# A change to a kernel

A Trainium2 kernel in Tile. Each change is traced through the code before it is run; then its result is given, and at the end why.

## The inputs

From the reference program:

~~~python
D_MODEL = 1024
BATCH = 1
SEQ = 256
DEPTH = 1
EPS = 1e-6
D_RNN = D_MODEL
RNN_BLOCKS = 8
RNN_BW = D_RNN // RNN_BLOCKS
CONV_W = 4
LRU_C = 8.0
N_HEADS = 8
HEAD_DIM = 128
D_ATT = N_HEADS * HEAD_DIM
MOBA_BLOCK = 256
MOBA_TOPK = 3
Q_CHUNK = 16
ROPE_DIMS = HEAD_DIM // 4
ROPE_THETA = 500000.0
N_BRANCH = 2
D_BRANCH = D_MODEL
D_IN = 2 * D_RNN + 3 * D_ATT + N_BRANCH * D_MODEL
N_EXPERTS = 32
TOP_K = 4
D_FF = D_MODEL
SWIGLU_LIMIT = 7.0
SWIGLU_ALPHA = 1.702
EXPERT_ROWS = 256
kernel_name = 'hybrid_rglru_moba_moe_adaln'
_drawn_inputs = setup_inputs
def setup_inputs(seed: int = 0) -> dict:
    key = jax.random.key(seed)
    ks = jax.random.split(key, 32)
    f32 = jnp.float32
    L = DEPTH
    def nrm(k, shape, scale):
        return jax.random.normal(k, shape, f32) * scale
    u = jax.random.uniform(ks[13], (L, D_RNN), f32, 0.9, 0.999)
    a0 = u ** (1.0 / LRU_C)
    return {
        'x': nrm(ks[0], (BATCH, SEQ, D_MODEL), 1.0),
        'c': nrm(ks[1], (BATCH, D_MODEL), 1.0),
        'positions': jnp.tile(jnp.arange(SEQ, dtype=jnp.int32)[None, :], (BATCH, 1)),
        'ada_w': nrm(ks[2], (L, D_MODEL, 6 * D_MODEL), 0.5 * D_MODEL ** -0.5),
        'ada_b': nrm(ks[3], (L, 6 * D_MODEL), 0.01),
        'norm1_g': 1.0 + nrm(ks[4], (L, D_MODEL), 0.02),
        'norm2_g': 1.0 + nrm(ks[5], (L, D_MODEL), 0.02),
        'w_in': nrm(ks[6], (L, D_MODEL, D_IN), D_MODEL ** -0.5),
        'conv_w': nrm(ks[7], (L, CONV_W, D_RNN), CONV_W ** -0.5),
        'conv_b': nrm(ks[8], (L, D_RNN), 0.01),
        'w_rg_a': nrm(ks[9], (L, RNN_BLOCKS, RNN_BW, RNN_BW), RNN_BW ** -0.5),
        'b_rg_a': nrm(ks[10], (L, D_RNN), 0.01),
        'w_rg_x': nrm(ks[11], (L, RNN_BLOCKS, RNN_BW, RNN_BW), RNN_BW ** -0.5),
        'b_rg_x': nrm(ks[12], (L, D_RNN), 0.01),
        'lru_lambda': jnp.log(a0) - jnp.log1p(-a0),
        'q_norm_g': 1.0 + nrm(ks[14], (L, HEAD_DIM), 0.02),
        'k_norm_g': 1.0 + nrm(ks[15], (L, HEAD_DIM), 0.02),
        'b_gate': nrm(ks[16], (L, N_BRANCH, D_MODEL), 0.01),
        'w_branch': nrm(ks[17], (L, N_BRANCH, D_BRANCH, D_MODEL), D_BRANCH ** -0.5),
        'w_out': nrm(ks[18], (L, D_MODEL, D_MODEL), D_MODEL ** -0.5),
        'w_router': nrm(ks[19], (L, D_MODEL, N_EXPERTS), D_MODEL ** -0.5),
        'b_router': nrm(ks[20], (L, N_EXPERTS), 0.01),
        'w_up': nrm(ks[21], (L, N_EXPERTS, D_MODEL, 2 * D_FF), D_MODEL ** -0.5),
        'b_up': nrm(ks[22], (L, N_EXPERTS, 2 * D_FF), 0.01),
        'w_down': nrm(ks[23], (L, N_EXPERTS, D_FF, D_MODEL), D_FF ** -0.5),
        'b_down': nrm(ks[24], (L, N_EXPERTS, D_MODEL), 0.01),
    }
def setup_inputs(seed=0):
    import zlib
    import numpy as np
    out = dict(_drawn_inputs(seed))
    spreads = {}
    factors = {'ada_b': 3.302,
     'norm1_g': 8.0,
     'norm2_g': 13.838,
     'conv_b': 5.976,
     'b_rg_a': 46.395,
     'b_rg_x': 40.402,
     'q_norm_g': 8.0,
     'k_norm_g': 8.0,
     'b_gate': 35.416,
     'b_router': 33.352,
     'b_up': 55.957,
     'b_down': 200.0}
    for name, (base, spread) in spreads.items():
        noise = np.random.default_rng([zlib.crc32(name.encode()), seed]).standard_normal(out[name].shape)
        drawn = base * np.exp(spread * noise) if base else spread * noise
        out[name] = __import__('jax').numpy.asarray(drawn.astype(out[name].dtype))
    for name, factor in factors.items():
        out[name] = (out[name] * factor).astype(out[name].dtype)
    return out
~~~

## The kernel

This version passes the check below. Parts that the changes do not touch are left out, as marked.

~~~python
from contextlib import ExitStack
import concourse.bass as bass
import concourse.tile as tile
from concourse import mybir
F32 = mybir.dt.float32
F32R = mybir.dt.float32r
BF16 = mybir.dt.bfloat16
I32 = mybir.dt.int32
AF = mybir.ActivationFunctionType
ALU = mybir.AluOpType
AX = mybir.AxisListType
ET = mybir.EngineType
PSUM = bass.MemoryType.PSUM
P = 128
D = 1024
S = 256
NT = S // P
KB = D // P
NH = 8
# ... lines 20 to 24 left out
NEG = -1e30
RING_A = 3
SM = {}
_o = 0
for _n, _w in (("c", 8), ("n1", 8), ("n2", 8), ("adab", 32), ("convw", 32), ("convb", 8),
               ("brga", 8), ("brgx", 8), ("lam", 8), ("bgate", 16)):
    SM[_n] = (_o, _o + _w)
    _o += _w
SMW = _o
RV = {}
_o = 0
for _n, _w in (("qg", 128), ("kg", 128), ("brouter", 32), ("freq", 16)):
    RV[_n] = (_o, _o + _w)
    _o += _w
RVW = _o
class Timed:
    RATE = {"act": (0.10, 0.00083), "dve": (0.07, 0.00104), "pool": (0.12, 0.0023), "pe": (0.0, 0.000427)}
    def __init__(self, engine, clock, name):
        self.engine, self.clock, self.name = engine, clock, name
    def __getattr__(self, op):
        f = getattr(self.engine, op)
# ... lines 46 to 56 stand in the diff
            return f(*args, **kw)
        return call
def body(ctx, tc, x, smalls, rowv, pos, ada, w_in, w_rg, w_br, w_out, w_router, adab,
         w_up, b_up, w_down, b_down, out, dump=None):
    nc = tc.nc
    clock = {"pe": 0.0, "act": 0.0, "dve": 0.0, "pool": 0.0}
    V, A = Timed(nc.vector, clock, "dve"), Timed(nc.scalar, clock, "act")
    G, T = Timed(nc.gpsimd, clock, "pool"), Timed(nc.tensor, clock, "pe")
# ... lines 65 to 74 stand in the diff
    sm = const.tile([P, SMW], F32, name="sm")
    nc.sync.dma_start(sm, smalls)
    x_sb = const.tile([P, NT, D], F32, name="x_sb")
    for t in range(NT):
        nc.sync.dma_start(x_sb[:, t, :], x[t * P:(t + 1) * P, :])
    rv = const.tile([P, RVW], F32, name="rv")
    def smc(n, i=None):
        a, b = SM[n]
        return sm[:, a:b] if i is None else sm[:, a + i:a + i + 1]
    def col(w, n):
        return const.tile([P, w], F32, name=n)
    jp = const.tile([P, P], F32, name="jp")
    G.iota(jp, pattern=[[1, P]], base=0, channel_multiplier=-1, allow_small_or_imprecise_dtypes=True)
    ident = const.tile([P, P], F32, name="ident")
    V.tensor_scalar(ident, jp, 0.0, None, op0=ALU.is_equal)
    mhalf = const.tile([P, 16], F32, name="mhalf")
    V.memset(mhalf, -0.5)
    def rsqrt_mean(out_, ss, n):
        w = out_.shape[-1]
        V.tensor_scalar(out_, ss, 1.0 / n, EPS, op0=ALU.mult, op1=ALU.add)
        G.tensor_tensor(out_, out_, mhalf[:, :w], op=ALU.pow)
    silc = col(8, "silc")
    A.activation(silc, smc("c"), AF.Tanh, scale=0.5)
    V.scalar_tensor_tensor(silc, silc, 1.0, smc("c"), op0=ALU.add, op1=ALU.mult)
    silb = const.tile([P, KB, 32], F32, name="silb")
    V.tensor_scalar(silb, silc.unsqueeze(2).to_broadcast([P, KB, 32]), 0.5, None, op0=ALU.mult)
    fl, f1, f2, fa, fps = ExitStack(), ExitStack(), ExitStack(), ExitStack(), ExitStack()
    frL = fl.enter_context(tc.tile_pool(name="frL", bufs=1))
    fr1 = f1.enter_context(tc.tile_pool(name="fr1", bufs=1, side="right"))
    early = fa.enter_context(tc.tile_pool(name="early", bufs=2, side="right"))
    psf = fps.enter_context(tc.tile_pool(name="psf", bufs=2, space=PSUM))
    def w4(name, shape=None, dt=F32):
        return frL.tile(shape or [P, 1024], dt, tag="w4", name=name, bufs=6)
    def w2(name, shape, dt=F32):
        return frL.tile(shape, dt, tag="w2", name=name, bufs=8)
    def mm_ps():
        return psf.tile([P, 4, 256], F32, tag="mm", name="mm", bufs=2)
    def tp_ps():
        return psf.tile([P, 512], F32, tag="tp", name="tp", bufs=2)
    def rg_ps():
        return psf.tile([P, 512], F32, tag="rg", name="rg", bufs=2)
# ... lines 116 to 126 stand in the diff
    at = [0]
    def prefetch(n=1):
        for _ in range(n):
# ... lines 130 to 136 stand in the diff
    nc.sync.dma_start(rv, bass.AP(tensor=rowv.tensor, offset=rowv.offset, ap=[[0, P], [1, RVW]]))
    for g in range(2):
        nc.sync.dma_start(wrg[g], w_rg[g])
    r1 = col(NT, "r1")
    ss1 = col(NT, "ss1")
    xh = [w4(f"xh{t}") for t in range(NT)]
    xhT = [w4("xhT", [P, 4, S]) for h in range(2)]
    for t in range(NT):
        A.activation(xh[t], x_sb[:, t, :], AF.Square, accum_out=ss1[:, t:t + 1])
        rsqrt_mean(r1[:, t:t + 1], ss1[:, t:t + 1], D)
        V.tensor_scalar(xh[t], x_sb[:, t, :], r1[:, t:t + 1], None, op0=ALU.mult)
        for h in range(2):
            tp = tp_ps()
            for j in range(4):
                k = 4 * h + j
                T.transpose(tp[:, j * P:(j + 1) * P], xh[t][:, k * P:(k + 1) * P], ident)
# ... lines 153 to 173 stand in the diff
        c = 2 * (i % 4)
        V.scalar_tensor_tensor(A_[:, c:c + 2], m[:, 2:4], 1.0, smc(gn)[:, c:c + 2], op0=ALU.add, op1=ALU.mult)
    def shift(part, k):
        c = 16 * part + 4 * (k // 2) + k % 2
        return mods[:, c:c + 1]
    h1h = fr1.tile([P, KB, S], F32R, name="h1h")
    h1l = fr1.tile([P, KB, S], F32R, name="h1l")
    h1 = [(h1h[:, k, :], h1l[:, k, :]) for k in range(KB)]
    def make_h1(k):
        hk = w2("hk", [P, S])
        A.activation(hk, xhT[k // 4][:, k % 4, :], AF.Identity, scale=A1[:, k:k + 1], bias=shift(0, k))
        V.tensor_copy(h1[k][0], hk)
        V.tensor_tensor(h1[k][1], hk, h1[k][0].bitcast(F32), op=ALU.subtract)
    def split(piece):
        hi = frL.tile([P, 512], F32R, tag="whi", name="whi", bufs=3)
        lo = frL.tile([P, 512], F32R, tag="wlo", name="wlo", bufs=3)
        acopy(hi, piece)
        V.tensor_tensor(lo, piece, hi.bitcast(F32), op=ALU.subtract)
        return hi, lo
    def tstep(ps, w, hl, k):
        (hi, lo), (wh, wl) = hl, w
        for b in range(4):
            c = slice(b * P, (b + 1) * P)
            first = k == 0 and b % 2 == 0
            T.matmul(ps[:, b, :], wh[:, c], hi, start=first, stop=False, skip_group_check=True)
            T.matmul(ps[:, b, :], wh[:, c], lo, start=False, stop=False, skip_group_check=True)
            T.matmul(ps[:, b, :], wl[:, c], hi, start=False, stop=k == KB - 1, skip_group_check=True)
    def rstep(ps, w, hl, k):
        (hi, lo), (wh, wl) = hl, w
        for t in range(NT):
            c = slice(t * P, (t + 1) * P)
            T.matmul(ps[:, t, :], hi[:, c], wh, start=k == 0, stop=False)
            T.matmul(ps[:, t, :], hi[:, c], wl, start=False, stop=False)
            T.matmul(ps[:, t, :], lo[:, c], wh, start=False, stop=k == KB - 1)
    side = []
    step = [0]
    def spawn(gen, lag=0, front=False):
        side.insert(0 if front else len(side), [gen, step[0] + lag])
    def run_one(ent):
        try:
            lag = next(ent[0])
        except StopIteration:
            side.remove(ent)
            return True
        if lag == "E":
            side.remove(ent)
            side.append(ent)
        ent[1] = step[0] + (lag if isinstance(lag, int) else 1)
        return lag != "W"
    def pump(force=0):
        for ent in list(side):
            late = max(clock["act"], clock["dve"]) - clock["pe"]
            if late > SLACK and force <= 0:
                break
# ... lines 228 to 233 stand in the diff
    def require(*evs):
        while not all(ev in ready for ev in evs):
            assert side, evs
            step[0] += 1
            pump(2)
    def drain():
        while side:
            step[0] += 1
            pump(9)
    LA = 2
    SLACK = 1.0
    class Group:
        def __init__(self, key, kind, hl, ks=range(KB), end=None, ps=None, last=True, need=None, pre=None):
            self.need, self.pre = need or (lambda k: ()), pre or (lambda k: ())
            self.key, self.kind, self.hl, self.ks, self.end, self.ps, self.last = key, kind, hl, list(ks), end, ps, last
    def run_groups(groups):
        steps = [(g, k) for g in groups for k in g.ks]
        ws = {}
        def emit_split(i):
            if i < len(steps):
                g, k = steps[i]
                require(*g.pre(k))
                gr_ = grans[g.key]
                ws[i] = split(gr_[:, k * 512:(k + 1) * 512])
                if g.last and k == g.ks[-1]:
                    grans.pop(g.key)
                    prefetch()
        m = min(clock.values())
        for c in clock:
            clock[c] = m
        for i in range(LA):
            emit_split(i)
        for i, (g, k) in enumerate(steps):
            emit_split(i + LA)
            if k == g.ks[0]:
                if g.ps is None:
                    g.ps = mm_ps()
                g.v = g.ps if g.kind == "t" else g.ps.rearrange("p (t a) b -> p t (a b)", t=NT)
            require(*g.need(k))
            hl = g.hl(k) if callable(g.hl) else g.hl[k]
            (tstep if g.kind == "t" else rstep)(g.v, ws.pop(i), hl, k)
            step[0] += 1
# ... lines 276 to 284 stand in the diff
    px0, px1 = mm_ps(), mm_ps()
    X0, X1 = ("i", 0), ("i", 1)
    identb = const.tile([P, P], BF16, name="identb")
    maskb = const.tile([P, P], BF16, name="maskb")
    trib = const.tile([P, P], BF16, name="trib")
    onesb = const.tile([P, P], BF16, name="onesb")
    sel = const.tile([96, NE], BF16, name="sel")
    iota = const.tile([P, CAP], F32, name="iota")
    rsel = const.tile([P, P], F32, name="rsel")
    ang = const.tile([P, NT, HALF], F32, name="ang")
    posf = col(NT, "posf")
    cos2 = const.tile([P, NT, 2, HALF], F32, name="cos2")
    sin2 = const.tile([P, NT, 2, HALF], F32, name="sin2")
    rr = const.tile([P, 2, NT, HALF], F32, name="rr")
    kk = const.tile([P, NT, HALF], F32, name="kk")
    sp2, spm4 = col(8, "sp2"), col(8, "spm4")
    t0, t1, t2 = col(8, "t0"), col(8, "t1"), col(8, "t2")
    hba, hbx, hbg = col(8, "hba"), col(8, "hbx"), col(16, "hbg")
    def prep():
        fr = rv[:, RV["freq"][0]:RV["freq"][1]]
# ... lines 305 to 339 left out
            V.scalar_tensor_tensor(r_, kk, -C2, r_, op0=ALU.mult, op1=ALU.add)
            V.scalar_tensor_tensor(r_, kk, -C3, r_, op0=ALU.mult, op1=ALU.add)
            if i:
                V.tensor_scalar(r_, r_, 1.5707963267948966, None, op0=ALU.add)
            V.tensor_scalar(r_, r_, PI, -PI, op0=ALU.min, op1=ALU.max)
            yield
        for i, dst in enumerate((sin2, cos2)):
            A.activation(dst[:, :, 1, :], rr[:, i], AF.Sin)
            G.tensor_scalar(dst[:, :, 0, :], dst[:, :, 1, :], float(2 * i - 1), None, op0=ALU.mult)
        G.tensor_copy(identb, ident)
        V.tensor_scalar(maskb, jp, 0.0, NEG, op0=ALU.is_gt, op1=ALU.mult)
        V.tensor_scalar(trib, jp, 0.0, None, op0=ALU.is_gt)
        yield
        G.memset(onesb, 1.0)
        for i in range(3):
            G.tensor_copy(sel[32 * i:32 * i + 32, :], identb[32 * i:32 * i + 32, 32 * i:32 * i + 32])
        G.iota(iota, pattern=[[1, CAP]], base=0, channel_multiplier=0, allow_small_or_imprecise_dtypes=True)
        G.memset(rsel, 0.0)
        for q in range(4):
            G.memset(rsel[32 * q:32 * q + (1 if q else 2), :], 1.0)
# ... lines 360 to 376 stand in the diff
    fa.close()
    fr2 = f2.enter_context(tc.tile_pool(name="fr2", bufs=1, side="right", reuse_waits="tile"))
    def e4(name, shape=None, dt=F32):
        return fr2.tile(shape or [P, 1024], dt, tag="e4", name=name, bufs=4)
    hrnn = [fr2.tile([P, 4, S], F32, tag=f"yr{g}", name=f"hrnn{g}") for g in range(2)]
    yr = [None, None]
    v_sb = fr2.tile([P, NT, D], F32, name="v_sb")
    qT = frL.tile([P, NH, S], F32, tag="qT", name="qT")
    kT = frL.tile([P, NH, S], F32, tag="kT", name="kT")
    def rnn(g, ps):
        xr = w4("xr", [P, 4, S])
        acopy(xr[:, :2], ps[:, :2])
        V.tensor_copy(xr[:, 2:], ps[:, 2:])
        yield "E"
        xc = w4("xc", [P, 4, S])
        for b in range(4):
            n = 4 * g + b
            A.activation(xc[:, b, :], xr[:, b, :], AF.Identity, scale=smc("convw", n), bias=smc("convb", n))
            for i in range(1, 4):
                V.scalar_tensor_tensor(xc[:, b, i:], xr[:, b, :S - i], smc("convw", 8 * i + n), xc[:, b, i:],
                                       op0=ALU.mult, op1=ALU.add)
            yield
        thx = e4("thx", [P, 4, S])
        s_ = e4("s_", [P, 4, S])
# ... lines 401 to 412 stand in the diff
            yield
        V.scalar_tensor_tensor(a_, a_, 1.0, s_, op0=ALU.add, op1=ALU.mult)
        A.activation(s_, s_, AF.Sqrt)
        yield
        V.tensor_scalar(a_, a_, -1.0, 1.0, op0=ALU.mult, op1=ALU.add)
        yield
        V.scalar_tensor_tensor(thx, thx, 1.0, xc, op0=ALU.add, op1=ALU.mult)
        yield
        V.scalar_tensor_tensor(s_, a_, 1.0, s_, op0=ALU.add, op1=ALU.mult)
        V.memset(s_[:, :, 0:1], 1.0)
        yield
        V.scalar_tensor_tensor(thx, thx, 0.5, s_, op0=ALU.mult, op1=ALU.mult)
        yield
        for b in range(4):
            V.tensor_tensor_scan(hrnn[g][:, b, :], a_[:, b, :], thx[:, b, :], 0.0, op0=ALU.mult, op1=ALU.add)
            if b % 2:
                yield
        ready.add(("hrnn", g))
    def qk_norm(n, gname, dst, ps):
        rows = [w2("qrow", [P, 4, HD]) for t in range(NT)]
# ... lines 433 to 435 left out
            pv = ps[:, t, :].rearrange("p (h d) -> p h d", d=HD)
            V.tensor_copy(rows[t], pv)
            sq = w2("sq", [P, 4, HD])
            for j in range(4):
                A.activation(sq[:, j, :], pv[:, j, :], AF.Square, accum_out=ssq[:, t, j:j + 1])
            yield "E" if t else 1
        rsqrt_mean(rq.rearrange("p t h -> p (t h)"), ssq.rearrange("p t h -> p (t h)"), HD)
        yield 2
        gr_ = rv[:, RV[gname][0]:RV[gname][1]]
        for t in range(NT):
            V.tensor_tensor(rows[t], rows[t], rq[:, t, :].unsqueeze(2).to_broadcast([P, 4, HD]), op=ALU.mult)
            V.tensor_tensor(rows[t], rows[t], gr_.unsqueeze(1).to_broadcast([P, 4, HD]), op=ALU.mult)
            ro = w2("ro", [P, 2, 4, 2 * HALF])
            c2 = cos2[:, t].rearrange("p a b -> p (a b)").unsqueeze(1).to_broadcast([P, 4, 2 * HALF])
            G.tensor_tensor(ro[:, 0], rows[t][:, :, :2 * HALF], c2, op=ALU.mult)
            for hf in range(2):
                s2 = sin2[:, t, hf, :].unsqueeze(1).to_broadcast([P, 4, HALF])
                G.tensor_tensor(ro[:, 1, :, hf * HALF:(hf + 1) * HALF],
                                rows[t][:, :, (1 - hf) * HALF:(2 - hf) * HALF], s2, op=ALU.mult)
            G.tensor_tensor(rows[t][:, :, :2 * HALF], ro[:, 0], ro[:, 1], op=ALU.add)
# ... lines 456 to 464 stand in the diff
    def take_v(n, ps):
        ready.add(("v", n))
        for t in range(NT):
            (V.tensor_copy if t else acopy)(v_sb[:, t, 512 * n:512 * n + 512], ps[:, t, :])
        yield
    scale = HD ** -0.5
    ya = []
    def attend(hp):
        yield from wait(("qg", hp // 2), ("kg", hp // 2), ("v", hp // 2), "prep")
# ... lines 474 to 480 stand in the diff
            sm_ = frL.tile([P, 2], F32, tag="smx", name="smx", bufs=3)
            for i in range(2):
                h = 2 * hp + i
# ... lines 484 to 492 stand in the diff
            V.reciprocal(sm_, sm_)
            for i in range(2):
                V.tensor_scalar(pr[:, i, :L], pr[:, i, :L], sm_[:, i:i + 1], None, op0=ALU.mult)
# ... lines 496 to 516 stand in the diff
            yield
    def gelu_mul(g, ps):
        gr_ = w4("gr", [P, 4, S])
        tt = w4("tt", [P, 4, S])
        acopy(gr_, ps)
        yield "E"
        A.activation(tt, gr_, AF.Square)
        yield
# ... lines 525 to 530 stand in the diff
        yield
        yield from wait(("hrnn", g))
        V.scalar_tensor_tensor(tt, tt, 0.5, hrnn[g], op0=ALU.mult, op1=ALU.mult)
        hi = fr2.tile([P, 4, S], F32R, tag=f"yr{g}", name=f"yrh{g}")
        lo = fr2.tile([P, 4, S], F32R, tag=f"yrl{g}", name=f"yrl{g}")
        yr[g] = (hi, lo)
        acopy(hi, tt)
        yield
        V.tensor_tensor(lo, tt, hi.bitcast(F32), op=ALU.subtract)
        ready.add(("yr", g))
        yield
    g_rows = {}
# ... lines 543 to 566 stand in the diff
        c = n // NE
        b0 = w2("b0", [P, 512])[:n]
        bp = frL.tile([P, 3, 512], BF16, tag="w4", name="bp", bufs=6)[:n]
        nc.gpsimd.dma_start(b0, src.rearrange("e (c j) -> (e c) j", j=512))
        yield 4
        for i in range(3):
            V.tensor_copy(bp[:, i, :], b0)
            if i < 2:
                V.tensor_tensor(b0, b0, bp[:, i, :], op=ALU.subtract)
            for j in range(c):
                nc.gpsimd.dma_start(dst[32 * i:32 * i + 32, j * 512:(j + 1) * 512], bp[j:n:c, i, :])
            yield
    wr = const.tile([P, KB, NE], F32, name="wr")
    crow = const.tile([P, NE], F32, name="crow")
    def router_prep():
        nc.gpsimd.dma_start(wr, w_router)
        yield from wait(*[("ada", i) for i in range(4, 8)])
        cb = w4("cb", [P, KB, P])
        yield
# ... lines 586 to 594 stand in the diff
        def run():
            for g in gens:
                yield from g
        return run()
    mix = {}
    m0 = [None, None]
    ths = {}
    def gates(br, g, ps):
        th = w4("gate", [P, 4, S])
        ths[br, g] = th
        for b in range(4):
            n = 8 * br + 4 * g + b
            A.activation(th[:, b, :], ps[:, b, :], AF.Tanh, scale=0.5, bias=hbg[:, n:n + 1])
            if b % 2:
                yield
        ready.add(("th", br, g))
    def zmul(br, g, pz):
        yield from wait(("th", br, g))
        th = ths[br, g]
        for h in range(2):
            c = slice(2 * h, 2 * h + 2)
            V.scalar_tensor_tensor(th[:, c], th[:, c], 1.0, pz[:, c], op0=ALU.add, op1=ALU.mult)
            if br == 0:
                m0[g] = th
                yield
                continue
            V.tensor_tensor(m0[g][:, c], m0[g][:, c], th[:, c], op=ALU.add)
            if not mix:
                mix["h"] = frL.tile([P, KB, S], F32R, tag="qT", name="mxh")
                mix["l"] = frL.tile([P, KB, S], F32R, tag="kT", name="mxl")
            o = slice(4 * g + 2 * h, 4 * g + 2 * h + 2)
            A.activation(mix["h"][:, o, :], m0[g][:, c], AF.Copy, scale=0.5)
            V.scalar_tensor_tensor(mix["l"][:, o, :], m0[g][:, c], 0.5, mix["h"][:, o, :].bitcast(F32),
                                   op0=ALU.mult, op1=ALU.subtract)
            ready.add(("mix", g, h))
            yield
    def scale_out(n):
        yield from wait(("g1b", n))
        gr_ = grans[("o", n)]
        for k in range(KB):
            c = slice(k * 512, (k + 1) * 512)
            G.tensor_tensor(gr_[:, c], gr_[:, c], g1b[:, n, :], op=ALU.mult)
# ... lines 637 to 667 stand in the diff
        def end(v):
            if (br, g) == (0, 0):
                spawn(bias3(bup, b_up, P))
            if (br, g) == (0, 1):
                spawn(bias3(bdn, b_down, 64))
                spawn(router_prep())
            if br == 1:
                spawn(scale_out(g), 2)
            return zmul(br, g, v)
        return end
    for br in range(2):
        for g in range(2):
            order += [Group(("i", 10 + 2 * br + g), "t", h1, end=lambda v, br=br, g=g: gates(br, g, v)),
                      Group(("b", 2 * br + g), "t", yparts(ya if br else yr), end=z_end(br, g),
                            need=(lambda k: [("ya", k)]) if br else (lambda k: [("yr", k // 4)]))]
    Y = x_sb
    ssn = const.tile([P, NT, 2], F32, name="ssn")
    r2 = col(NT, "r2")
    lg = const.tile([P, NT, NE], F32, name="lg")
    x1T = {}
# ... lines 688 to 700 stand in the diff
        A.activation(sq, Y[:, t, 512 * n:512 * n + 512], AF.Square, accum_out=ssn[:, t, n:n + 1])
    def wo_end(ps):
        for t in range(NT):
# ... lines 704 to 710 stand in the diff
    slots = []
    eg = []
    def nxt(n=1):
        for _ in range(n):
            if len(eg) < len(nxt_src):
                i = len(eg)
                eg.append(load(nxt_src[i], slots[i % len(slots)]))
    run_groups(order)
    drain()
    f2.close()
    f1.close()
    ringB = ctx.enter_context(tc.tile_pool(name="ringB", bufs=3, side="right", reuse_waits="tile"))
    slots += [ringA, ringB, ringB, ringB, ringA, ringA]
    nxt(4)
    mixp = lambda k: (mix["h"][:, k, :], mix["l"][:, k, :])
    wo = [Group(("o", n), "r", mixp, end=wo_end if n == 0 else None, pre=lambda k, n=n: [("so", n, k)],
                need=lambda k: [("mix", k // 4, k % 4 // 2)]) for n in range(2)]
    run_groups(wo)
    drain()
    nxt(2)
    pl = [rg_ps(), rg_ps()]
# ... lines 732 to 738 stand in the diff
    for t in range(NT):
        for k in range(KB):
            T.matmul(pl[t][:, :NE], x1T[k // 4][:, k % 4, t * P:(t + 1) * P], wr[:, k, :],
                     start=k == 0, stop=k == KB - 1)
        V.scalar_tensor_tensor(lg[:, t, :], pl[t][:, :NE], r2[:, t:t + 1], crow, op0=ALU.mult, op1=ALU.add)
    fps.close()
    fl.close()
    ringC = ctx.enter_context(tc.tile_pool(name="ringC", bufs=2, side="right", reuse_waits="tile"))
    slots += [ringC, ringC]
    wk = ctx.enter_context(tc.tile_pool(name="wk", bufs=2, reuse_waits="tile"))
    pse = ctx.enter_context(tc.tile_pool(name="pse", bufs=1, space=PSUM))
    nxt(2)
    gate = const.tile([P, NT, NE], F32, name="gate")
    Mk = const.tile([P, NT, NE], F32, name="Mk")
    Mb = const.tile([P, NT, NE], BF16, name="Mb")
    posn = const.tile([P, NT, NE], F32, name="posn")
    gsum = col(NT, "gsum")
    nmx = col(NT, "nmx")
    x2h = wk.tile([P, NT, D], F32R, name="x2h", bufs=1)
    x2l = wk.tile([P, NT, D], F32R, name="x2l", bufs=1)
    m8x = const.tile([P, NT, 8], F32, name="m8x")
    G.memset(m8x, 3e38)
    for t in range(NT):
# ... lines 762 to 768 left out
        A.activation(x2h[:, t, :], Y[:, t, :], AF.Copy, scale=r2[:, t:t + 1])
        A.activation(gate[:, t, :], lg[:, t, :], AF.Exp, bias=nmx[:, t:t + 1])
    pp = pse.tile([P, 512], F32, tag="tt", name="pp")[:, :3 * NE].rearrange("p (a b) -> p a b", b=NE)
    T.matmul(pp[:, 0, :], trib, Mb[:, 0, :], start=True, stop=False, skip_group_check=True)
    T.matmul(pp[:, 1, :], onesb, Mb[:, 0, :], start=False, stop=False, skip_group_check=True)
    T.matmul(pp[:, 1, :], trib, Mb[:, 1, :], start=False, stop=False, skip_group_check=True)
    T.matmul(pp[:, 2, :], onesb, Mb[:, 0, :], start=False, stop=False, skip_group_check=True)
    T.matmul(pp[:, 2, :], onesb, Mb[:, 1, :], start=False, stop=True, skip_group_check=True)
# ... lines 777 to 782 left out
    def al(pool, shape, dt, tag, bufs):
        if cache[0] is None:
            return pool.tile(shape, dt, tag=tag, name=tag, bufs=bufs)
        i = cache[1].get(tag, 0)
        cache[1][tag] = i + 1
        key = (tag, i % (1 if tag in ("xTe", "pg") else bufs))
        if key not in cache[0]:
            cache[0][key] = pool.tile(shape, dt, tag=tag, name=tag, bufs=bufs)
        return cache[0][key]
    def onehot(pairs, w):
        oh = al(wk, [P, NT, 2 * CAP], F32R, "oh", 2)
        for t in range(NT):
            for i, (e, off) in enumerate(pairs):
# ... lines 796 to 798 left out
    def gather_half(xT, oh, n, hh):
        pg = al(pse, [P, 4, P], F32, "ga", 2)
        for j in range(4):
            k = 4 * hh + j
            i = 0
            for t in range(NT):
                for src in (x2h, x2l):
                    T.matmul(pg[:, j, :n], src[:, t, k * P:(k + 1) * P], oh[:, t, :n],
                             start=j == 0 and i == 0, stop=i == 3, skip_group_check=True)
                    i += 1
        for j in range(4):
            k = 4 * hh + j
            if j % 2:
                V.tensor_scalar(xT[:, k, :n], pg[:, j, :n], A2[:, k:k + 1], shift(1, k), op0=ALU.mult, op1=ALU.add)
            else:
                A.activation(xT[:, k, :n], pg[:, j, :n], AF.Identity, scale=A2[:, k:k + 1], bias=shift(1, k))
# ... lines 815 to 827 left out
    def up(e, xT, c0, wu, w, p, ac):
# ... lines 829 to 832 left out
        def cols(src, base, q):
            if ng == 2:
                return src[:, base + q * 512:base + (q + 1) * 512]
            v = src[:, base + (q // 2) * 512:base + (q // 2 + 1) * 512].rearrange("p (a c) -> p a c", a=2)
# ... lines 837 to 840 left out
        for q in range(ng):
            T.matmul(outp(q), selb, cols(bup, p * D, q), start=True, stop=False, skip_group_check=True,
                     tile_position=(0, w * q))
        for k in range(KB):
            for q in range(ng):
                T.matmul(outp(q), xT[:, k, c0:c0 + w], cols(wu[2 * p + k // 4], (k % 4) * D, q),
# ... lines 847 to 857 left out
    def scat_mats(pg, w):
        ng = P // w
        res = {}
        for h in range(ng // 2):
            po = al(pse, [P, 512], F32, "tt", 1).rearrange("p (a b) -> p a b", b=P)
            for i in range(2):
                q = 2 * h + i
                for t in range(NT):
                    a = P - w - w * q
                    T.transpose(po[:, 2 * i + t, :], pg[:, t, a:a + P], ident)
            og = al(wk, [P, 4, P], F32, "og", 2)
            acopy(og, po)
# ... lines 870 to 873 left out
    def act_T(ac, w):
# ... lines 875 to 877 left out
        for j in range(nj):
            T.transpose(pt_[:, j * P:(j + 1) * P], ac[:, j * P:(j + 1) * P], ident)
# ... lines 880 to 885 left out
    def down(pd, aT, wdp, w, p):
        ng = P // w
        n = D // ng
        for i in range(4):
            for q in range(ng):
                T.matmul(pd[w * q:w * q + w, :n], aT[:, i, :w], wdp[:, i * D + q * n:i * D + (q + 1) * n],
                         start=False, stop=p == 1 and i == 3, skip_group_check=True, tile_position=(0, w * q))
    def down_bias(e, w):
# ... lines 894 to 897 left out
        for q in range(ng):
            T.matmul(pd[w * q:w * q + w, :n], selb, bdn[:, q * n:(q + 1) * n],
                     start=True, stop=False, skip_group_check=True, tile_position=(0, w * q))
        return pd
    def scatter(pd, og, w, after=None):
# ... lines 903 to 907 left out
        else:
            for q in range(ng):
                r = slice(w * q, w * q + w)
                V.tensor_tensor(ds[r, :n], pd[r, :n], g2b[r, (q % 2) * n:(q % 2 + 1) * n], op=ALU.mult)
        for q in range(ng):
            for t in range(NT):
                sc = al(pse, [P, 512], F32, "sc", 2)[:, :n]
                T.matmul(sc, og[q, t], ds[:, :n], start=True, stop=True)
                yv = Y[:, t, q * n:(q + 1) * n]
                V.tensor_tensor(yv, yv, sc, op=ALU.add)
                if after is not None:
                    after(t, q, yv)
    SUB = 32
    NSUB = (S - CAP) // SUB
# ... lines 922 to 932 left out
    def write_out(t, q, yv):
        nc.sync.dma_start(out[t * P:(t + 1) * P, q * 512:(q + 1) * 512], yv)
    oh = onehot([(0, 0), (1, 0)], CAP)
    for t in range(NT):
        V.scalar_tensor_tensor(x2l[:, t, :], Y[:, t, :], r2[:, t:t + 1], x2h[:, t, :].bitcast(F32),
# ... lines 938 to 943 left out
    for e in range(NE):
# ... lines 945 to 947 left out
        cv = nc.values_load(cnt[0:1, e:e + 1], engines=engs, min_val=0, max_val=S)
        pg = slots_of(e, 0, CAP)
        acs = []
        for p in range(2):
            ac = al(wk, [P, 256], F32, "ac", 2)
            up(e, xT, c0, wu, CAP, p, ac)
            acs.append(ac)
# ... lines 955 to 979 left out
def layout(i):
# ... lines 981 to 983 left out
    def colv(v):
        return v.reshape(-1, P).T
# ... lines 986 to 1008 left out
    return {
        "x": a("x")[0], "smalls": sm, "rowv": rowv, "pos": a("positions")[0].reshape(NT, P).T, "ada": ada,
# ... lines 1011 to 1013 left out
def kernel(**inputs):
    import numpy as np
    import concourse.bacc as _bacc
    from concourse.bass_utils import run_bass_kernel_spmd as _run
    nc = _bacc.Bacc("TRN2", target_bir_lowering=False, num_devices=1)
    arrays, args = {}, {}
    for name, v in layout(inputs).items():
        v = np.ascontiguousarray(v)
        arrays[f"in_{name}"] = v
        args[name] = nc.dram_tensor(f"in_{name}", v.shape, mybir.dt.from_np(v.dtype), kind="ExternalInput").ap()
    args["out"] = nc.dram_tensor("out", (S, D), F32, kind="ExternalOutput").ap()
    with tile.TileContext(nc) as tc, ExitStack() as ctx:
        body(ctx, tc, **args)
    r = _run(nc, [arrays], core_ids=[0])
    return r.results[0]["out"].reshape(1, S, D)
~~~

## The check

Each version is built for the chip and then run in the instruction-level simulator with its race detector on. The run must end, and the outputs must be finite and agree with the reference within bounds. A version can fail by a data race, a semaphore race, a deadlock, NaN or inf, wrong values, a read of memory that it has not written, or a refusal by the build. The simulator fills memory that was never written with NaN and refuses most reads of bytes that still belong to an earlier tile. Tile gives a tile its slot at its first write; tiles of one tag take their slots in the order in which the code first writes them, while other ready work may be reordered; a deadlock over slots is found when the kernel is built.

## Change 1, to the kernel above

~~~diff
--- before.py
+++ after.py
@@ -46,11 +46,17 @@
         def call(*args, **kw):
             o = args[0] if args else kw["out"]
             n = 1
-            for d in o.shape[1:]:
-                n *= d
+            for a in (o, *args[1:2]):
+                m = 1
+                for d in getattr(a, "shape", (1,))[1:]:
+                    m *= d
+                n = max(n, m)
             fixed, each = self.RATE[self.name]
             if self.name == "pe":
                 dt = args[1].dtype
+                n = 1
+                for d in o.shape[1:]:
+                    n *= d
                 n *= 4 if dt == F32 and op == "matmul" else 2 if dt == F32 else 1
                 n *= o.shape[0] / P
             self.clock[self.name] += fixed + each * n
@@ -65,10 +71,12 @@
     ctx.enter_context(tc.manual_schedule())
     const = ctx.enter_context(tc.tile_pool(name="const", bufs=1))
     ringA = ctx.enter_context(tc.tile_pool(name="ringA", bufs=RING_A))
-    def load(src, pool=None):
+    def load(src, pool=None, cut=1):
         pool = pool or ringA
         g = pool.tile([P, 4096], F32, tag="gran", name="gran")
-        nc.sync.dma_start(g, src)
+        for h in range(cut):
+            c = slice(h * 4096 // cut, (h + 1) * 4096 // cut)
+            nc.sync.dma_start(g[:, c], src[:, c])
         return g
     pos_i = const.tile([P, NT], I32, name="pos_i")
     nc.scalar.dma_start(pos_i, pos)
@@ -116,11 +124,15 @@
     def acopy(o, i):
         A.activation(o, i, AF.Copy)
     seq = [("a", 0), ("i", 0), ("e", 1), ("e", 2), ("i", 1), ("e", 3)]
-    for n, w in enumerate((2, 4, 6, 3, 5, 7, 8, 9)):
-        seq += [("i", w), ("a", 4 + n)]
+    later = [("i", 2), ("i", 4), ("i", 6), ("i", 3), ("i", 5), ("i", 7), ("i", 8), ("i", 9)]
     for br in range(2):
         for g in range(2):
-            seq += [("i", 10 + 2 * br + g), ("b", 2 * br + g)]
+            later += [("i", 10 + 2 * br + g), ("b", 2 * br + g)]
+    after = {}
+    for n in range(8):
+        after[later[(3 * n) // 2]] = 4 + n
+    for w in later:
+        seq += [w] + ([("a", after[w])] if w in after else [])
     seq += [("o", 0), ("o", 1)]
     srcs = {"a": ada, "e": ada, "i": w_in, "b": w_br, "o": w_out}
     grans = {}
@@ -130,7 +142,7 @@
             if at[0] < len(seq):
                 k, i = seq[at[0]]
                 at[0] += 1
-                grans[("a" if k == "e" else k, i)] = load(srcs[k][i], early if k == "e" else ringA)
+                grans[("a" if k == "e" else k, i)] = load(srcs[k][i], early if k == "e" else ringA, 2)
     prefetch(2)
     wrg = [w4("wrg", [P, 2, 4, P]) for g in range(2)]
     prefetch(3)
@@ -153,21 +165,29 @@
             (V.tensor_copy if h else acopy)(xhT[h][:, :, t * P:(t + 1) * P], tp.rearrange("p (j s) -> p j s", j=4))
     mods = const.tile([P, 32], F32, name="mods")
     A1, A2 = col(8, "A1"), col(8, "A2")
-    def ada_mm(i, pf=1):
+    def ada_mm(i, pf, ps):
         g = grans.pop(("a", i))
-        ps = rg_ps()
         for k in range(KB):
             q = k % 4
             T.matmul(ps[32 * q:32 * q + 32, :], silb[:, k, :], g[:, k * 512:(k + 1) * 512],
                      start=k < 4, stop=k >= 4, skip_group_check=True, tile_position=(0, 32 * q))
+        prefetch(pf)
+    def ada_R(ps):
         R = w2("adaR", [P, 512])
         acopy(R, ps)
-        prefetch(pf)
         return R
+    def ada_now(i, pf):
+        ps = rg_ps()
+        ada_mm(i, pf, ps)
+        return ada_R(ps)
     def ada_tr(i, R, A_, gn):
         tp = tp_ps()
+        ada_t1(R, tp)
+        ada_t2(i, tp, A_, gn)
+    def ada_t1(R, tp):
         for j in range(4):
             T.transpose(tp[:, j * P:(j + 1) * P], R[:, j * P:(j + 1) * P], ident)
+    def ada_t2(i, tp, A_, gn):
         m = mods[:, 4 * i:4 * i + 4]
         V.tensor_reduce(m, tp.rearrange("p (j q r) -> p j q r", j=4, r=32)[:, :, :, 0], axis=AX.X, op=ALU.add)
         V.tensor_tensor(m, m, smc("adab")[:, 4 * i:4 * i + 4], op=ALU.add)
@@ -228,6 +248,14 @@
             if ent[1] <= step[0] and run_one(ent):
                 force -= 1
     ready = set()
+    held = {"tp": 0, "rg": 0}
+    def take(kind):
+        while held[kind] >= 2:
+            yield "W"
+        held[kind] += 1
+        return tp_ps() if kind == "tp" else rg_ps()
+    def give(kind):
+        held[kind] -= 1
     def wait(*evs):
         while not all(ev in ready for ev in evs):
             yield "W"
@@ -276,9 +304,11 @@
             if k == g.ks[-1] and g.end is not None:
                 e = g.end(g.v)
                 if e is not None:
-                    spawn(e, front=True)
+                    spawn(e, lag=1, front=True)
+                if g.key in after:
+                    spawn(ada_side(after[g.key]), front=True)
             pump()
-    R = ada_mm(0, 0)
+    R = ada_now(0, 0)
     ada_tr(0, R, A1, "n1")
     make_h1(0)
     make_h1(1)
@@ -360,17 +390,17 @@
         ready.add("prep")
     spawn(prep(), 1)
     run_groups([Group(X0, "t", h1, (0, 1), ps=px0, last=False)])
-    R = ada_mm(1, 2)
+    R = ada_now(1, 2)
     ada_tr(1, R, A1, "n1")
     make_h1(2)
     make_h1(3)
-    R = ada_mm(2, 0)
+    R = ada_now(2, 0)
     run_groups([Group(X0, "t", h1, (2, 3), ps=px0, last=False)])
     ada_tr(2, R, A1, "n1")
     make_h1(4)
     make_h1(5)
     run_groups([Group(X0, "t", h1, (4, 5), ps=px0, last=False), Group(X1, "t", h1, range(4), ps=px1, last=False)])
-    R = ada_mm(3, 0)
+    R = ada_now(3, 0)
     ada_tr(3, R, A1, "n1")
     make_h1(6)
     make_h1(7)
@@ -401,12 +431,14 @@
         a_ = w4("a_", [P, 4, S])
         for b in range(4):
             n = 4 * g + b
-            pr = rg_ps()
+            pr = yield from take("rg")
             T.matmul(pr[:, :S], wrg[g][:, 0, b, :], xc[:, b, :], start=True, stop=False, skip_group_check=True)
             T.matmul(pr[:, S:], wrg[g][:, 1, b, :], xc[:, b, :], start=False, stop=True, skip_group_check=True)
+            yield
             tha = w2("tha", [P, S])
             A.activation(tha, pr[:, :S], AF.Tanh, scale=0.5, bias=hba[:, n:n + 1])
             A.activation(thx[:, b, :], pr[:, S:], AF.Tanh, scale=0.5, bias=hbx[:, n:n + 1])
+            give("rg")
             yield
             A.activation(s_[:, b, :], tha, AF.Tanh, scale=sp2[:, n:n + 1], bias=sp2[:, n:n + 1])
             A.activation(a_[:, b, :], tha, AF.Exp, scale=spm4[:, n:n + 1], bias=spm4[:, n:n + 1])
@@ -456,9 +488,11 @@
             yield
         yield 2
         for t in range(NT):
-            tp = tp_ps()
+            tp = yield from take("tp")
             for j in range(4):
                 T.transpose(tp[:, j * P:(j + 1) * P], rows[t][:, j, :], ident)
+            yield
+            give("tp")
             acopy(dst[:, 4 * n:4 * n + 4, t * P:(t + 1) * P], tp.rearrange("p (j s) -> p j s", j=4))
             yield
         ready.add((gname, n))
@@ -474,7 +508,7 @@
         prs = []
         for t in range(NT):
             L = (t + 1) * P
-            ps = rg_ps()
+            ps = yield from take("rg")
             pr = w2("prob", [P, 2, S])
             prs.append(pr)
             mx = frL.tile([P, 2], F32, tag="mx", name="mx", bufs=3)
@@ -484,9 +518,12 @@
                 T.matmul(ps[:, i * S:i * S + L], qT[:, h, t * P:(t + 1) * P], kT[:, h, :L],
                          start=i == 0, stop=False, skip_group_check=True)
                 T.matmul(ps[:, i * S + t * P:i * S + L], identb, maskb, start=False, stop=True, skip_group_check=True)
+            yield
             sv = ps.rearrange("p (i s) -> p i s", i=2)[:, :, :L]
             V.tensor_reduce(mx, sv, axis=AX.X, op=ALU.max)
             V.tensor_scalar(mx, mx, -scale, None, op0=ALU.mult)
+            yield
+            give("rg")
             for i in range(2):
                 A.activation(pr[:, i, :L], sv[:, i, :], AF.Exp, scale=scale, bias=mx[:, i:i + 1], accum_out=sm_[:, i:i + 1])
             yield
@@ -496,21 +533,27 @@
             yield
         for i in range(2):
             h = 2 * hp + i
-            tp = tp_ps()
+            tp = yield from take("tp")
             T.transpose(tp[:, :P], prs[0][:, i, :P], ident)
             T.transpose(tp[:, P:2 * P], prs[1][:, i, :P], ident)
             T.transpose(tp[:, 2 * P:3 * P], prs[1][:, i, P:], ident)
+            yield
+            give("tp")
             pT = w2("pT", [P, 3 * P])
             (V.tensor_copy if i else acopy)(pT, tp[:, :3 * P])
             yield
-            po = tp_ps()
+            if h % 4 == 0:
+                yield from wait(("hrnn", h // 4))
+                ya.append((e4("yah", [P, 4, S], F32R), e4("yal", [P, 4, S], F32R)))
+            po = yield from take("tp")
             T.matmul(po[:, :S], v_sb[:, 0, h * P:(h + 1) * P], pT[:, :S], start=True, stop=False, skip_group_check=True)
             T.matmul(po[:, P:S], v_sb[:, 1, h * P:(h + 1) * P], pT[:, S:], start=False, stop=True, skip_group_check=True)
-            if h % 4 == 0:
-                ya.append((e4("yah", [P, 4, S], F32R), e4("yal", [P, 4, S], F32R)))
+            yield
+            give("tp")
             yt = w2("ya", [P, S])
             acopy(yt, po[:, :S])
-            hi, lo = ya[-1][0][:, h % 4, :], ya[-1][1][:, h % 4, :]
+            yield
+            hi, lo = (y[:, h % 4, :] for y in ya[h // 4])
             V.tensor_copy(hi, yt)
             V.tensor_tensor(lo, yt, hi.bitcast(F32), op=ALU.subtract)
             ready.add(("ya", h))
@@ -525,6 +568,7 @@
         V.tensor_scalar(tt, tt, 0.044715, 1.0, op0=ALU.mult, op1=ALU.add)
         yield
         V.tensor_tensor(tt, tt, gr_, op=ALU.mult)
+        yield
         A.activation(tt, tt, AF.Tanh, scale=0.7978845608028654)
         yield
         V.scalar_tensor_tensor(tt, tt, 1.0, gr_, op0=ALU.add, op1=ALU.mult)
@@ -543,24 +587,34 @@
     g1b = frL.tile([P, 2, 512], F32, name="g1b")
     g2b = const.tile([P, 512], F32, name="g2b")
     def ada_side(i):
-        R = ada_mm(i)
+        ps = yield from take("rg")
+        ada_mm(i, 1, ps)
+        yield
+        give("rg")
+        R = ada_R(ps)
+        yield
         if i < 8:
-            yield 2
-            ada_tr(i, R, A2, "n2")
+            tp = yield from take("tp")
+            ada_t1(R, tp)
+            yield
+            give("tp")
+            ada_t2(i, tp, A2, "n2")
             ready.add(("ada", i))
             return
-        yield
         nc.gpsimd.dma_start(R[1:2, :], adab[i - 8:i - 7, :])
         yield 8
-        rp = rg_ps()
+        rp = yield from take("rg")
         if i < 10:
             T.matmul(rp, rsel, R, start=True, stop=True)
+            yield
             V.tensor_copy(g1b[:, i - 8, :], rp)
             ready.add(("g1b", i - 8))
         else:
             q = slice(64 * (i - 10), 64 * (i - 9))
             T.matmul(rp[q, :], rsel[:, :64], R, start=True, stop=True, tile_position=(0, q.start))
+            yield
             V.tensor_copy(g2b[q, :], rp[q, :])
+        give("rg")
     bup = const.tile([96, 2 * D], BF16, name="bup")
     bdn = const.tile([96, D], BF16, name="bdn")
     def bias3(dst, src, n):
@@ -586,9 +640,11 @@
         for k in range(KB):
             G.tensor_copy(cb[:, k, :], shift(1, k).to_broadcast([P, P]))
         yield 6
-        pc = rg_ps()
+        pc = yield from take("rg")
         for k in range(KB):
             T.matmul(pc[:, :NE], cb[:, k, :], wr[:, k, :], start=k == 0, stop=k == KB - 1)
+        yield
+        give("rg")
         V.tensor_tensor(crow, pc[:, :NE], rv[:, RV["brouter"][0]:RV["brouter"][1]], op=ALU.add)
         G.tensor_tensor(wr, wr, A2.unsqueeze(2).to_broadcast([P, KB, NE]), op=ALU.mult)
     def then(*gens):
@@ -637,31 +693,28 @@
             ready.add(("so", n, k))
             if k % 2:
                 yield
-    def qk_end(n, gname, dst, ai):
+    def qk_end(n, gname, dst):
         def end(v):
-            spawn(ada_side(ai), front=True)
             return qk_norm(n, gname, dst, v)
         return end
-    def v_end(n, ai):
+    def v_end(n):
         def end(v):
-            spawn(ada_side(ai), front=True)
             spawn(then(attend(2 * n), attend(2 * n + 1)), 1)
             return take_v(n, v)
         return end
-    def gr_end(g, ai):
+    def gr_end(g):
         def end(v):
-            spawn(ada_side(ai), front=True)
             return gelu_mul(g, v)
         return end
     order = [Group(X1, "t", h1, (4, 5), ps=px1, last=False),
              Group(X0, "t", h1, (6, 7), ps=px0, end=lambda v: rnn(0, v)),
              Group(X1, "t", h1, (6, 7), ps=px1, end=lambda v: rnn(1, v))]
     for n in range(2):
-        order += [Group(("i", 2 + n), "r", h1, end=qk_end(n, "qg", qT, 4 + 3 * n)),
-                  Group(("i", 4 + n), "r", h1, end=qk_end(n, "kg", kT, 5 + 3 * n)),
-                  Group(("i", 6 + n), "r", h1, end=v_end(n, 6 + 3 * n))]
+        order += [Group(("i", 2 + n), "r", h1, end=qk_end(n, "qg", qT)),
+                  Group(("i", 4 + n), "r", h1, end=qk_end(n, "kg", kT)),
+                  Group(("i", 6 + n), "r", h1, end=v_end(n))]
     for g in range(2):
-        order.append(Group(("i", 8 + g), "t", h1, end=gr_end(g, 10 + g)))
+        order.append(Group(("i", 8 + g), "t", h1, end=gr_end(g)))
     def yparts(y):
         return lambda k: tuple(p[:, k % 4, :] for p in y[k // 4])
     def z_end(br, g):
@@ -688,13 +741,13 @@
     def resid(n, t, ps):
         yv = Y[:, t, 512 * n:512 * n + 512]
         V.tensor_tensor(yv, yv, ps[:, t, :], op=ALU.add)
-    def x1_T(n, t):
+    def x1_T1(n, t, tp):
+        yv = Y[:, t, 512 * n:512 * n + 512]
+        for j in range(4):
+            T.transpose(tp[:, j * P:(j + 1) * P], yv[:, j * P:(j + 1) * P], ident)
+    def x1_T2(n, t, tp):
         if n not in x1T:
             x1T[n] = w4("x1T", [P, 4, S])
-        yv = Y[:, t, 512 * n:512 * n + 512]
-        tp = tp_ps()
-        for j in range(4):
-            T.transpose(tp[:, j * P:(j + 1) * P], yv[:, j * P:(j + 1) * P], ident)
         (V.tensor_copy if t else acopy)(x1T[n][:, :, t * P:(t + 1) * P], tp.rearrange("p (j s) -> p j s", j=4))
     def x1_ss(n, t):
         sq = w2("sq2", [P, 512])
@@ -704,7 +757,11 @@
             resid(0, t, ps)
         yield 2
         for t in range(NT):
-            x1_T(0, t)
+            tp = yield from take("tp")
+            x1_T1(0, t, tp)
+            yield
+            give("tp")
+            x1_T2(0, t, tp)
             x1_ss(0, t)
             yield
     nxt_src = [(w_up[e, j] if j < 4 else w_down[e, j - 4]) for e in range(NE) for j in range(6)]
@@ -732,7 +789,9 @@
     for t in range(NT):
         resid(1, t, wo[1].v)
     for t in range(NT):
-        x1_T(1, t)
+        tp = tp_ps()
+        x1_T1(1, t, tp)
+        x1_T2(1, t, tp)
         x1_ss(1, t)
         V.tensor_tensor(r2[:, t:t + 1], ssn[:, t, 0:1], ssn[:, t, 1:2], op=ALU.add)
         rsqrt_mean(r2[:, t:t + 1], r2[:, t:t + 1], D)
~~~

### Trace

1. The hunks, in order.
- `Timed.call`: size estimate; moves `clock`, hence `pump` order.
- `load`: `cut` halves of one `gran` tile.
- `seq`: ada granules 4..11 repositioned; new dict `after`.
- `prefetch`: `cut=2`.
- `ada_mm` split into `ada_mm`, `ada_R`, `ada_now`; `ada_tr` into `ada_t1`, `ada_t2`.
- `held`, `take`, `give`: counters over PSUM tags `tp`, `rg` (bufs 2 each).
- `run_groups`: `lag=1` for end generators; spawns `ada_side`.
- `ada_now` calls 0..3.
- `rnn`, `qk_norm`, `attend`, `ada_side`, `router_prep`, `wo_end`: take/give and new yields; `attend` moves the `e4` allocation and indexes `ya[h // 4]`.
- `gelu_mul`: one yield.
- `qk_end`, `v_end`, `gr_end`: lose the `ada_side` spawn.
- `x1_T` split; tail call adapted.

2. `load`: columns 0:2048 and 2048:4096 are both written, same dtype, sync queue. The tile is fully covered.

3. `after`: (3n)//2 gives 0,1,3,4,6,7,9,10, so i2→4, i4→5, i3→6, i5→7, i7→8, i8→9, i10→10, b0→11. The sequence after e3: i2 a4 i4 a5 i6 i3 a6 i5 a7 i7 a8 i8 a9 i9 i10 a10 b0 a11 i11 b1 ... o0 o1. Group order i2 i4 i6 i3 i5 i7 i8 i9 i10 b0 agrees with it. Every key of `after` is a group with an `end`, so all eight `ada_side` are spawned. Keys i0, i1, o0, o1 are not in `after`.

4. Is each granule loaded before it is popped? Five visible prefetches (a0 i0 e1 e2 i1), then `ada_now(1, 2)` loads e3 and i2. Popping i0 loads a4, popping i1 loads i4. Ring A holds i2, a4, i4. `emit_split` runs two steps ahead.
- i2 step 5: pop i2, load a5. Step 6 splits i4, present. `ada_side(4)` loads i6.
- pop i4 loads i3; `ada_side(5)` loads a6; pop i6 loads i5; pop i3 loads a7; side 6 loads i7; pop i5 loads a8; side 7 loads i8; pop i7 loads a9; side 8 loads i9; pop i8 loads i10; side 9 loads a10; pop i9 loads b0; pop i10 loads a11; side 10 loads i11.
Each group granule that a side loads is needed at least six steps after that side's spawn. A `pump` that skips six steps on `late > SLACK`, or a blocked `take("rg")`, would raise a KeyError. The side sits at the front and holders of `rg` release within two turns. This margin depends on `clock` and is not computed here.

5. Ring A slots, 3 bufs: load m reuses the slot of load m−3. Ring loads number 1..: a0, i0, i1, i2, a4, i4, a5, i6, i3, a6. a5 follows i2, emitted at the pop of i2, after its last split. i6 follows a4, emitted by `prefetch(pf)` after the a4 matmuls. i3 follows i4, at its pop. a6 follows a5, i5 follows i6, a7 follows i3. Each prefetch replaces the tile just consumed, so no load is emitted ahead of its slot's last reader.

6. Do take/give keep two live tiles? `take` allocates and the matmuls follow in the same turn, so first writes follow allocation order. `give` stands in the same turn as the last reader in `rnn`, `qk_norm`, `attend`, `router_prep`, `wo_end` and `ada_side`; no yield lies between `give` and that read. No generator takes a second tile while holding one, so the counters form no cycle.

7. A count limit does not fix which slot frees. Tile A is held, B taken and given, C taken: C may use B's slot, since slots come at first write from what is free. If C were tied to A's slot, PE would wait for A's readers on ACT or DVE. These need A's earlier matmuls and the work emitted ahead of them on ACT and DVE; a cycle would need some of that, such as a reader of C or a split waiting for a `whi` slot, to wait for C's matmuls or for PE work behind them. In `attend` A is held over two yields (take, reduce, Exp). C taken in A's second turn is read one turn later, by which time A's Exp has mostly been emitted. No cycle follows from the printed lines.

8. `lag=1` on end generators, tag `mm` bufs 2. Group g ends at step s; its readers start one pump later. Group g+1 takes the other tile; g+2 needs this slot eight steps on. The tight place is the start: X0 (6,7) ends, X1 (6,7) runs two steps, then i2 calls `mm_ps()`. `rnn(0)` is due at the pump after X1's k=6, with one more pump after k=7. At that pump `rnn(1)` is at the front but not due. If both pumps break on `late`, i2's matmuls are emitted first and wait on PE for the `acopy` of px0. That copy is on ACT behind splits that wait on `whi` slots (3 bufs, LA 2), which i2's stalled matmuls would hold only if the copy were delayed a further step or more. `run_groups` resets clocks, and a `tstep` adds about 12×256×0.000427 = 1.3 to PE against about 0.5 ACT and 0.6 DVE per split, so `late` is negative and `rnn(0)` runs at once.

9. `ya` indexing. Chains 0 (heads 0–3) and 1 (heads 4–7) append at h=0 and h=4. Could h=4 append first? h=0 needs `hrnn 0`, h=4 needs `hrnn 1` and `v 1`, three groups later. `rnn(0)` starts two steps before `rnn(1)` and is long finished by then; chain 0 has 24 steps for about nine turns. The order holds, and `ya[h // 4]` is safer than `ya[-1]` under overlap.

10. `e4` slots, 4 bufs: thx, s_ of both rnn groups fill them. `wait(("hrnn", 0))` places yah0/yal0 after all readers of rnn(0)'s tiles; `hrnn 1` does likewise. `ready.add(("ya", h))` follows both writes.

11. `take_v` adds `("v", n)` before its copies in the same turn, so `attend` reads `v_sb` after them. `attend` is spawned with lag 1 and waits on that event.

12. `w2` slots, 8 bufs, with longer lifetimes. Among the tiles that may be live together: two `qrow`, `sq` or `ro`, two `prob`, `pT`, `ya`, `adaR` (held over `yield 8`), `tha`, `b0`. Two overlapping `qk_norm` add two. The usual overlap is six to eight; a ninth write emitted on ACT ahead of the freeing reader would deadlock at build if that reader depends on ACT work behind the write. The exact interleave depends on `clock`. `adaR` for sides 9–11 now falls in later groups, away from `qk_norm`, which lowers the peak.

13. Events. `g1b` 0 and 1 come from sides 8 and 9, before `scale_out` waits. `router_prep` waits on ada 4..7, all spawned by i5. `g2b` rows 0:64 and 64:128 are written by sides 10 and 11 before `drain()`. In `ada_side`, the DMA into `R[1:2]` follows `ada_R` on the same tile and precedes the `rsel` matmul; Tile orders them. `R` is fully written by `acopy(R, ps)`.

14. Tail. `x1T[n]` is allocated at its first write in `x1_T2`. The direct `tp_ps()` and `rg_ps()` calls come after `drain()`, with both counters at zero. No engine gains an illegal operand: PSUM is read by ACT and DVE only, and space is unchanged.

15. Weighing. No certain fault appears. Arithmetic is unchanged. The riskiest places are slot pressure on `w2` and PSUM tiles held over yields, with a build-time deadlock as the failure, and the granule margin of step 4. The PSUM case is closed by `while held[kind] >= 2: yield "W"` with `give` beside the last reader. The forecast is a pass.

Verdict before the run: it passes the check (chance of passing: 62 in 100).

### Result

The version passed the check.

## Why change 1 passed

A near version read memory that it had not written, or went out of bounds:

~~~text
RuntimeError: Attempt to read data for sbuf tensor yah_1417 (id: 258) accessed memory that's potentially conflicting with
  - s__718 (line 410, 
~~~

From that version to this one:

~~~diff
--- before.py
+++ after.py
@@ -543,9 +543,10 @@
             (V.tensor_copy if i else acopy)(pT, tp[:, :3 * P])
             yield
+            if h % 4 == 0:
+                yield from wait(("hrnn", h // 4))
+                ya.append((e4("yah", [P, 4, S], F32R), e4("yal", [P, 4, S], F32R)))
             po = yield from take("tp")
             T.matmul(po[:, :S], v_sb[:, 0, h * P:(h + 1) * P], pT[:, :S], start=True, stop=False, skip_group_check=True)
             T.matmul(po[:, P:S], v_sb[:, 1, h * P:(h + 1) * P], pT[:, S:], start=False, stop=True, skip_group_check=True)
-            if h % 4 == 0:
-                ya.append((e4("yah", [P, 4, S], F32R), e4("yal", [P, 4, S], F32R)))
             yield
             give("tp")
@@ -553,5 +554,5 @@
             acopy(yt, po[:, :S])
             yield
-            hi, lo = ya[-1][0][:, h % 4, :], ya[-1][1][:, h % 4, :]
+            hi, lo = (y[:, h % 4, :] for y in ya[h // 4])
             V.tensor_copy(hi, yt)
             V.tensor_tensor(lo, yt, hi.bitcast(F32), op=ALU.subtract)
~~~

The riskiest place is which `ya` pair a head writes. `v_end` starts one chain for heads 0–3 and, three groups (24 steps) later, one for heads 4–7. A chain gets at most one turn per step.

With the new yields `attend` has 18, so head 3's write comes on turn 36. Head 4 appends after 10 yields, about step 35. The chains can overlap.

The near version wrote through `ya[-1]`. A late head of the first chain, likely head 3, then landed in the second pair, yet `ready.add(("ya", h))` still fired. The branch matmul read `y[k // 4]`, whose `yah` columns were unwritten and still belonged to `s_`, an earlier `e4` tile. That fits the message: a read of `yah_1417` conflicting with `s__718`. The head is not named.

`for y in ya[h // 4]` gives writer and reader the same index, a rule from the code. `wait(("hrnn", h // 4))` puts each pair after its `rnn` group's `e4` readers; its separate effect is not run.

The kernel before the change also used `ya[-1]`. A chain there had 16 yields, likely inside the 24 steps. On a chip the stale read would likely give wrong values (not run).

The trace in hindsight. Step 9 reached the protecting line but only called it "safer"; step 15 ranked other risks higher.

Step 3 is false: "i7→8, i8→9, i10→10, b0→11". Indices 6, 7, 9, 10 of `later` give i8→8, i9→9, b0→10, i11→11.

Step 4 inherits this: "pop i5 loads a8" is false; it loads i8, and side 7 loads a8. Its KeyError after six skipped steps is false too: `prefetch` takes the next entry of `seq`, so if side 4 has not run, the pop of i4 loads i6 one step before i6's first split.

Step 9's "about nine turns" is false: ten yields precede the append. It did not count the 36 yields of the whole chain.

Steps 4, 7 and 12 rested on uncomputed interleaves. The pass settles, for this build, the granule margin, `w2` pressure and PSUM holds.

To carry over. When yields are added to generators that share a growing list of tiles, count each chain's turns against the gap between their starts. Check that the writer indexes the list as the reader does, not by its last entry.
